# A change to a kernel

A Trainium2 kernel in raw Bass. Each change is traced through the code before it is run; then its result is given, and at the end why.

## The inputs

From the reference program:

~~~python
D_MODEL = 1024
BATCH = 1
SEQ = 256
DEPTH = 2
GRID_W = 64
CTX_LEN = 256
HEAD_DIM = 64
N_SLOTS = D_MODEL // HEAD_DIM
CONV_CH = D_MODEL // 2
CONV_W = 3
NA_HEADS = N_SLOTS // 2
NA_ROWS = 8
NA_COLS = 16
SWA_HEADS = N_SLOTS // 2
SWA_KV_HEADS = max(1, SWA_HEADS // 4)
SWA_WINDOW = 128
BLOCK = 128
DIFF_HEADS = N_SLOTS // 4
D_FF = 256 * math.ceil(8 * D_MODEL / 3 / 256)
N_EXPERTS = 8
TOP_K = 2
D_FF_EXPERT = D_FF // 2
ROPE_THETA = 10000.0
EPS = 1e-6
NEG = -1e30
N_EVEN = (DEPTH + 1) // 2
N_ODD = DEPTH // 2
NA_W = NA_HEADS * HEAD_DIM
EV_Q = 3 * CONV_CH + NA_W
EV_KV = 2 * NA_W
EV_OUT = CONV_CH + NA_W
C_Q = SWA_HEADS * HEAD_DIM
C_KV = SWA_KV_HEADS * HEAD_DIM
D_QK = DIFF_HEADS * 2 * HEAD_DIM
D_V = DIFF_HEADS * 2 * HEAD_DIM
OD_Q = C_Q + D_QK
OD_KV = 2 * C_KV + D_QK + D_V
OD_OUT = C_Q + D_V
NORM_EPS = 1e-6
D_FF_2 = 2816
CONV_CH_2 = 1024
CONV_WIDTH = 31
SSM_D_INNER = 1024
SSM_HEAD_DIM = 64
SSM_HEADS = SSM_D_INNER // SSM_HEAD_DIM
SSM_GROUPS = 2
def setup_inputs(seed=0):
    out = dict(first_inputs(seed))
    for name, value in second_inputs(seed + 1).items():
        if name != "x":
            out[name + "_2"] = value
    return out
def setup_inputs(seed=0):
    import zlib
    import numpy as np
    out = dict(_drawn_inputs(seed))
    spreads = {}
    factors = {'ev_q_g': 8.0,
     'ev_k_g': 8.0,
     'ev_rpb': 8.0,
     'od_cq_g': 8.0,
     'od_ck_g': 8.0,
     'od_sink': 8.0,
     'od_dq_g': 6.592,
     'od_dk_g': 3.808,
     'od_lam_q1': 2.892,
     'od_lam_k2': 4.086,
     'od_subln_g': 3.364,
     'conv_dw_b_2': 2.708,
     'conv_ln_b_2': 5.211,
     'ssm_conv_b_2': 3.173}
    for name, (base, spread) in spreads.items():
        noise = np.random.default_rng([zlib.crc32(name.encode()), seed]).standard_normal(out[name].shape)
        drawn = base * np.exp(spread * noise) if base else spread * noise
        out[name] = jnp.asarray(drawn.astype(out[name].dtype))
    for name, factor in factors.items():
        out[name] = (out[name] * factor).astype(out[name].dtype)
    return out
~~~

## The kernel

This version passes the check below. Parts that the changes do not touch are left out, as marked.

~~~python
from contextlib import ExitStack
import concourse.bass as bass
from concourse import mybir
import numpy as np
F32 = mybir.dt.float32
F32R = mybir.dt.float32r
ACT = mybir.ActivationFunctionType
ALU = mybir.AluOpType
AX = mybir.AxisListType
P = 128
TOK = 256
NT = TOK // P
D = 1024
# ... lines 14 to 35 left out
def twice(count, ahead):
    if count.turn is None:
        return 2 * count.n + ahead
    return count.turn * (2 * count.per) + (2 * count.n + ahead)
# ... lines 40 to 51 left out
        self.eng, self.sem, self.plan, self.key, self.n = eng, sem, plan, key, 0
    def put(self, ins, name=None):
        ins.then_inc(self.sem, 1)
        self.n += 1
        for each in name if isinstance(name, tuple) else (name,):
            if each:
                self.plan["new"][each] = (self.key, self.n)
        return ins
# ... lines 60 to 62 left out
def constants():
# ... lines 64 to 66 left out
    after = (i[:, None] > i[None, :]) * 1.0
# ... lines 68 to 73 left out
    before = np.broadcast_to((e[None, :] < e[:, None]).reshape(1, -1) * 1.0, (P, EXPERTS * EXPERTS))
    iota = np.broadcast_to(np.arange(TOK + 1) * 1.0, (P, TOK + 1))
    base = np.concatenate([ident, upto, after, lat, ctx, before, pick, iota], 1)
# ... lines 77 to 81 left out
    band = np.where(np.abs(key - tok[..., None]) <= 128, 0.0, -1e30)
# ... lines 83 to 97 left out
def program(nc, a, out, plan):
# ... lines 99 to 102 left out
    def sem(name):
        if name not in sems:
            sems[name] = ctx.enter_context(nc.semaphore(name))
        return sems[name]
# ... lines 107 to 122 left out
    ident, upto, after = kb[:, 0:P], kb[:, P:2 * P], kb[:, 2 * P:3 * P]
    pick_lat, pick_ctx = kb[:, 3 * P:4 * P], kb[:, 4 * P:5 * P]
    before = kb[:, 5 * P:5 * P + 64]
# ... lines 126 to 165 left out
    R_O = region("o", pl=([P, NT, OW], F32), pc=([P, NT, OW - OQ], F32), sq=([P, NT, QK], F32),
                 gain=([P, 4, HD], F32), qT=([P, 8, TOK], F32), kT=([P, 6, 2 * TOK], F32),
                 band=([P, NT, TOK], F32R), rope=([P, 2, NT, HD], F32), one=([P, P], F32R),
# ... lines 169 to 175 left out
    R_M = region("m", hhi=([P, FT, TOK], F32R), hlo=([P, FT, TOK], F32R), xmhi=([P, NT, D], F32R),
# ... lines 177 to 185 left out
    psum = [ctx.enter_context(nc.psum_tensor(f"bank{i}", [P, N], F32)) for i in range(8)]
    G, U, O, T = psum[0:2], psum[2:4], psum[4:6], psum[6:8]
# ... lines 188 to 212 left out
    class Load:
        def __init__(self, eng):
            self.eng, self.r = eng, Count()
        def unit(self, src, kt, n):
            slot = self.r.n % RAWS
            if self.r.n >= RAWS:
                self.eng.wait_ge(sem("w_lo"), twice(self.r, 2 - 2 * RAWS))
            to = raw[slot][:, 0:3:2, 0:n] if kt == 2 else raw[slot][:, 0:kt, 0:n]
            self.eng.dma_start(to, src).then_inc(sem(f"raw_in{slot}"), 16)
            self.r.n += 1
        def after(self, name):
            if not plan["dry"]:
                key, n = old[name]
                self.eng.wait_ge(sem(f"{key}_done"), n)
# ... lines 227 to 229 left out
    class Split:
        def __init__(self, eng, high):
            self.eng, self.high = eng, high
            self.r = Count()
            self.used = Count()
            self.total = old.get("units", (0, 10 ** 6))[1]
            self.beside, self.steps, self.tiles_out = None, 0, 0
            self.shapes, self.until = {}, None
        def with_(self, beside):
            self.beside, self.steps = beside, 0
        def half(self, j):
# ... lines 241 to 247 left out
            if self.high:
# ... lines 249 to 253 left out
                if 2 * self.r.n + j >= 4:
                    self.eng.wait_ge(sem("w_used"), twice(self.r, j - 3))
                nc.scalar.activation(whole, part, ACT.Copy).then_inc(sem("w_hi"), 1)
            else:
                self.eng.wait_ge(sem("w_hi"), twice(self.r, j + 1))
                nc.vector.tensor_tensor(wlo[s][:, 0:rows, 0:n], part, whole.bitcast(F32), ALU.subtract)\
                    .then_inc(sem("w_lo"), 1)
        def step(self, between=None):
            ahead = self.until is None or self.r.n < self.until
            if ahead:
                self.half(0)
            self.used.n += 1
            if between:
                self.eng.wait_ge(sem("w_used"), twice(self.used, 0))
                between()
            if ahead:
                self.half(1)
                self.r.n += 1
            if self.beside:
                self.beside(self.steps)
                self.steps += 1
        def last(self, work):
            self.used.n += 1
            work(lambda: self.eng.wait_ge(sem("w_used"), twice(self.used, 0)))
        def late(self, j):
            self.half(j)
            if j == 1:
                self.r.n += 1
        def first(self):
            self.until = None
            for _ in range(2):
                self.half(0)
                self.half(1)
                self.r.n += 1
# ... lines 288 to 295 stand in the diff
                need = self.needs.pop((t, k0), None)
                if need:
                    need()
                tok = slice(t * P, t * P + P)
                for j, (b0, b1) in enumerate(((0, cut), (cut, kt))):
                    s = (2 * self.r.n + j) % 4
                    if t == 0:
                        self.eng.wait_ge(sem("w_lo"), twice(self.r, j + 1))
# ... lines 304 to 309 left out
                    if t == len(banks) - 1:
                        ins.then_inc(sem("w_used"), 1)
# ... lines 312 to 314 left out
        def unit(self, xh, xl, k0, kt, n, banks, start, stop):
            if (0, k0) in self.needs:
                return self.tile_by_tile(xh, xl, k0, kt, n, banks, start, stop)
            cut = 1 if kt == 2 else 2
            for j, (b0, b1) in enumerate(((0, cut), (cut, kt))):
                s = (2 * self.r.n + j) % 4
                self.eng.wait_ge(sem("w_lo"), twice(self.r, j + 1))
                need = self.needs.pop(k0 + b0, None)
# ... lines 323 to 328 stand in the diff
                        wk = k - b0
                        first = start and k == 0
                        last = stop and k == kt - 1
                        nc.tensor.matmul(bank[:, 0:n], xk_h, whi[s][:, wk, 0:n], start=first, stop=False)
# ... lines 333 to 337 left out
                ins.then_inc(sem("w_used"), 1)
            self.r.n += 1
        def tiles_apart(self, xh, xl, n, pairs, ready):
            for t in range(NT):
                ready(t)
                tok = slice(t * P, t * P + P)
                for u, banks in enumerate(pairs):
                    for j in range(2):
                        s = (2 * (self.r.n + u) + j) % 4
                        if t == 0:
                            self.eng.wait_ge(sem("w_lo"), twice(self.r, 2 * u + j + 1))
# ... lines 349 to 353 left out
                        if t == NT - 1:
                            ins.then_inc(sem("w_used"), 1)
# ... lines 356 to 459 left out
    class FfnAct(Ffn):
        def turned_hi(self, n, tile):
            def work():
# ... lines 463 to 473 left out
        def pair(self, n, former, tile, roots=None):
            def silu():
# ... lines 476 to 478 left out
                for t in range(NT):
                    ins = nc.scalar.activation(sg[:, t, 0:n], G[t][:, 0:n], ACT.Silu,
                                               scale=row_root(t) if self.raw else 1.0)
# ... lines 482 to 487 left out
        def down(self, f, post=None):
# ... lines 489 to 498 left out
    class FfnDve(Ffn):
        def turned_lo(self, n, tile):
            def work():
# ... lines 502 to 528 left out
        def down(self, f, post=None):
            ws = widths(f)
            last = len(spans(f // P)) - 1
            for c, banks in enumerate((O, U)):
                def half_of_y():
                    if post:
                        post(c, banks).then_inc(sem("y_done"), 1)
# ... lines 536 to 539 left out
                for n, _ in enumerate(spans(f // P)):
                    if post and c and n == last:
# ... lines 542 to 544 left out
                        def work(done):
# ... lines 546 to 549 left out
                        self.s.last(work)
# ... lines 551 to 555 left out
    def dense(side, post=None, roots=None):
# ... lines 557 to 561 left out
        else:
            side.pair(N, None, 0, roots=roots)
# ... lines 564 to 570 left out
        else:
            side.down(FF, post)
# ... lines 573 to 579 left out
        def after(self, *names):
            for name in names:
                if plan["dry"]:
                    continue
                key, n = old[name]
                self.eng.wait_ge(sem(f"{key}_done"), n)
    def blocks(cols_, order):
        return [b if isinstance(b, tuple) else (b, min(N, cols_ - b)) for b in (order or range(0, cols_, N))]
    def narrow_units(s, k, cols_, order):
        units = [n for _, n in blocks(cols_, order) for _ in range(k // P // 4)]
        s.shapes.update({s.used.n + i: (2, 2, n) for i, n in enumerate(units) if n < N})
    def project_load(ld, w, k, cols_, first=0, extra=None, order=None):
        for i, (c0, n) in enumerate(blocks(cols_, order)):
            ld.columns(w, k, first + c0, n)
            if extra:
                extra(i)
    def project_pe(e, s, xs, cols_, tag, extra=None, order=None, by_tile=False):
        for i, (c, n) in enumerate(blocks(cols_, order)):
            if e.outs.n >= 3:
                e.eng.wait_ge(sem("out_done"), e.outs.n - 2)
            total = sum(k for _, _, k in xs)
            done = 0
            for xh, xl, k in xs:
                for k0 in range(0, k, 4):
                    banks = (G, U, O)[e.outs.n % 3]
                    if by_tile and c + N >= cols_ and done + 4 == total:
                        s.tile_by_tile(xh, xl, k0, 4, n, banks, done == 0, True, "tile_out")
                    else:
                        s.unit(xh, xl, k0, 4, n, banks, done == 0, done + 4 == total)
                    done += 4
# ... lines 610 to 616 stand in the diff
            def take():
                if post:
                    post(c // N, banks)
                    e.eng.sem_inc(sem("out_done"), 1)
                    return
                if roots and i == 0:
                    roots()
                for t in range(NT):
                    ins = nc.scalar.activation(to(t, c, n), banks[t][:, 0:n], ACT.Copy,
                                               scale=scale(t) if scale else 1.0)
                ins.then_inc(sem("out_done"), 1)
            for u in range(k // P // 4):
                if post and c + N >= cols_ and u == k // P // 4 - 1:
# ... lines 630 to 636 stand in the diff
    def project_dve(e, s, k, cols_, extra=None, post=None, order=None):
        narrow_units(s, k, cols_, order)
        for i, (c, n) in enumerate(blocks(cols_, order)):
            banks = (G, U, O)[e.outs.n % 3]
            for u in range(k // P // 4):
                if post and c + N >= cols_ and u == k // P // 4 - 1:
                    s.last(lambda done: post(1, banks, done))
                    continue
                s.step((lambda: post(c // N, banks)) if post and u == k // P // 4 - 1 else None)
            e.outs.n += 1
            if extra:
                extra(i)
    def tiled(dep, t):
        return dep + str(t) if dep.endswith(":h") else dep
    def rms_act(e, src, tag, *deps):
        for t in range(NT):
            e.after(*(tiled(dep, t) for dep in deps))
# ... lines 654 to 669 left out
    def norm_banks(e, projection):
        if projection == "first":
            return [psum[1], psum[5], psum[6], psum[7]]
        if projection == "beside":
            return G + T
        if not projection:
            return U + O
        pairs = [G, U, O]
        pairs.pop(e.outs.n % 3)
        return pairs[0] + pairs[1]
    def norm_act(e, src, tag, scale, shift, *deps, between=None):
        banks = norm_banks(e, norm_kind(tag))
        if tag == "in_e0":
            e.after(*deps)
        else:
            rms_act(e, src, tag, *deps)
        if between:
            between()
        for k in range(KD):
# ... lines 689 to 692 left out
            e.put(nc.scalar.activation(xf[:, k, :], bank, ACT.Identity, bias=bias, scale=scale(k)),
# ... lines 694 to 701 left out
    def norm_dve(e, src, tag, to=None, between=None):
# ... lines 703 to 746 left out
        s.needs[(0, 0)] = lambda: e.after(f"{tag}:x00")
        s.needs[(1, 0)] = second_tile
        s.needs[(0, 4)] = lambda: e.after(f"{tag}:x01")
        s.needs[(1, 4)] = lambda: e.after(f"{tag}:x11")
# ... lines 751 to 823 left out
        for n, (row, to) in enumerate(vec_sums(p)):
# ... lines 825 to 889 left out
    def resid_half_dve(e, hh, tag, outs, c):
        e.after(tag + ":gate")
        e.eng.wait_ge(sem("out_done"), outs + c + 1)
# ... lines 893 to 900 left out
    def resid_scale_dve(e, tag, outs, c):
        e.after(tag + ":gate")
        e.eng.wait_ge(sem("out_done"), outs + c + 1)
# ... lines 904 to 912 left out
    def resid_dve(e, hh, tag, outs=None, banks=GATES):
        e.after(tag + ":gate")
        if outs is not None:
            e.eng.wait_ge(sem("out_done"), outs)
# ... lines 917 to 926 left out
    def side_load(e, dst, src, name):
        e.eng.dma_start(dst, src).then_inc(sem("in_" + name), 16)
# ... lines 929 to 970 left out
    def late(l, st, chunk_, turn_=None):
        chunks, turn_at = LATE[l, st]
        def extra(i):
            for c in chunks.get(i, ()):
                chunk_(c)
            if turn_ and i == turn_at:
                turn_()
        return extra
# ... lines 979 to 987 left out
    def mod_chunk_pe(e, s):
        if e.outs.n >= 3:
            e.eng.wait_ge(sem("out_done"), e.outs.n - 2)
# ... lines 991 to 1002 left out
    def mod_pe(e, s):
        e.after("spad")
        for n, c in enumerate(EARLY):
# ... lines 1006 to 1008 left out
            if n == 1:
                e.eng.wait_ge(sem("out_done"), 2)
# ... lines 1011 to 1015 left out
    def last_early_pe(e):
        e.eng.wait_ge(sem("out_done"), 4)
        e.put(column_products(EARLY_COLS[1], mr, EARLY[2:4]), "mod0:cols1")
        e.after("in_e0:x1")
    def late_pe(e, s, l, st):
        def turn_():
            e.eng.wait_ge(sem("out_done"), e.outs.n - 1)
# ... lines 1023 to 1025 left out
    def mod_chunk_act(e, s, c):
        bank = (G, U, O)[e.outs.n % 3][0]
        part, c0 = c // 2, c * N % D
        to = {0: mr[0:4, c0:c0 + N], 1: mr[0:4, D + c0:D + c0 + N], 2: gates[0:4, 0, c0:c0 + N],
              3: late_rows[0:4, c0:c0 + N], 4: late_rows[0:4, D + c0:D + c0 + N],
              5: gates[0:4, 1, c0:c0 + N]}[part]
        def take():
            nc.scalar.activation(to, bank[0:4, :], ACT.Copy).then_inc(sem("out_done"), 1)
# ... lines 1034 to 1044 left out
    def first_norm_act(e, half):
        banks = norm_banks(e, "first")
        scale, shift = modulated(0, 0, 0)
# ... lines 1048 to 1056 left out
    def mod_columns_dve(e, i, gain, cols_, name, bank=None):
# ... lines 1058 to 1060 left out
        for st in range(2):
# ... lines 1062 to 1081 left out
        for st in range(2):
# ... lines 1083 to 1090 left out
    class Early:
# ... lines 1092 to 1111 left out
        def cut_dve(self, e, s, r):
            e.after(f"{self.tag}:xe{r}")
            e.eng.wait_ge(sem("w_used"), twice(s.used, 0))
# ... lines 1115 to 1127 left out
    def scores_of(it, i):
        bank, n, adds = SC[i % 2], it["n"], it["adds"]
        ins = nc.tensor.matmul(bank[:, 0:n], it["q"], it["k"], start=True, stop=not adds)
        for j, (l_, r_) in enumerate(adds):
            ins = nc.tensor.matmul(bank[:, 0:r_.shape[-1]], l_, r_, start=False, stop=j == len(adds) - 1)
        return ins
# ... lines 1134 to 1142 left out
    def attn_pe(e, base, items, ready, *deps, turn=None, aside=None, tb=None):
        e.after(*deps)
        last = len(items)
        tb = base if tb is None else tb
        def scores(i):
            if ready:
                ready(e, i)
            if i >= 2:
                e.eng.wait_ge(sem("exp_done"), base + i - 1)
            scores_of(items[i], i).then_inc(sem("scores"), 1)
# ... lines 1153 to 1157 left out
        scores(0)
        for i in range(last):
            if i + 1 < last:
                scores(i + 1)
            e.eng.wait_ge(sem("exp_done"), base + i + 1)
# ... lines 1163 to 1172 left out
    def attn_dve(e, base, items, every=None, tb=None):
        tb = base if tb is None else tb
        def take(i):
# ... lines 1176 to 1180 left out
        for i, it in enumerate(items):
            e.eng.wait_ge(sem("scores"), base + i + 1)
            nc.vector.tensor_reduce(negm[:, i:i + 1], SC[i % 2][:, 0:it["n"]], AX.X, ALU.max, negate=True)\
                .then_inc(sem("max_done"), 1)
            if i >= 1:
                take(i - 1)
            if every:
                every(i)
        take(len(items) - 1)
    def attn_act(e, base, items, also=None, tb=None):
        tb = base if tb is None else tb
        for i, it in enumerate(items):
            if also:
                also(i)
            e.eng.wait_ge(sem("max_done"), base + i + 1)
            if i >= 2:
# ... lines 1197 to 1210 stand in the diff
            if items[i].get("o_free"):
                e.after(items[i]["o_free"])
            product_of(items[i], place[i]).then_inc(sem("out_ready"), 1)
        def turn_over(i):
            u = place[i]
            if items[i].get("pair"):
                e.after(f"merged{i}")
            else:
                e.eng.wait_ge(sem("exp_done"), base + i + 1)
# ... lines 1220 to 1233 stand in the diff
                turn_over(i)
                if waiting is not None:
                    outputs(waiting)
                waiting = i
            odd_aside_pe(e, i)
        def last_turn():
# ... lines 1240 to 1246 stand in the diff
            e.eng.wait_ge(sem("scores"), base + i + 1)
            col = negm[:, it["col"]:it["col"] + 1]
            if "floor" in it:
                e.link(nc.vector.tensor_reduce(col, SC[i % 2][:, :], AX.X, ALU.max, negate=True))
# ... lines 1251 to 1259 stand in the diff
            e.eng.wait_ge(sem("prob_turned"), base + u + 1)
            if u >= 2:
# ... lines 1262 to 1268 stand in the diff
            held = i - 4
            if held >= 0:
                if held in place:
                    e.eng.wait_ge(sem("prob_turned"), base + place[held] + 1)
                else:
                    e.after(f"merged{held + 1}")
            c = it["col"]
            nc.scalar.activation(rows4[i % 4], SC[i % 2][:, :], ACT.Exp, bias=negm[:, c:c + 1], accum_out=den[:, c:c + 1])\
                .then_inc(sem("exp_done"), 1)
            if i - 2 in place and "pair" in it:
                take(i - 2)
        take(len(items) - 1)
# ... lines 1281 to 1292 left out
        items = []
# ... lines 1294 to 1308 left out
    EV_ORDER = [c * N for c in (3, 4, 0, 1, 2, 5)]
# ... lines 1310 to 1316 left out
    def even_pool(e):
# ... lines 1318 to 1322 left out
        for hd in range(NA_H):
            if hd >= 2:
                e.eng.wait_ge(sem("scores"), 2 * (hd - 1))
# ... lines 1326 to 1363 left out
    def even_ctx_dve(e, i, outs):
        if i < NT:
            if i == 0:
                e.eng.wait_ge(sem("out_done"), outs)
# ... lines 1368 to 1383 left out
    def even_lat_act(e, i, outs):
# ... lines 1385 to 1390 left out
        if i in (6, 7):
            if i == 6:
                e.eng.wait_ge(sem("out_done"), outs + 3)
            even_squares_act(e, 0, i - 6)
    def even_ctx_act(e, i, outs):
        if i == 4:
            even_q_out(e, 0, T)
        if i == 6:
            e.eng.wait_ge(sem("out_done"), outs + 3)
# ... lines 1400 to 1416 left out
    def even_ctx_pe(e, i):
# ... lines 1418 to 1430 left out
        if i == 4:
            e.after("convT0", "qk_e:1")
            e.put(turn_pairs(T, rows_(1), 2048), "kT_ps1")
            e.eng.wait_ge(sem("out_done"), e.outs.n - 1)
# ... lines 1435 to 1462 left out
    def conv_tile_dve(e, st, b, to=None, gate=None):
        to = xf if to is None else to
# ... lines 1465 to 1482 left out
    def heads_out_dve(e, tag, n_items, base, head_at):
        e.eng.wait_ge(sem("out_ready"), base + n_items)
        e.eng.wait_ge(sem("exp_done"), base + n_items)
# ... lines 1486 to 1505 left out
    pl, pc, sq, gain, qTo, kTo, band, rope, unit_, gcos, gsin, gcol = (
# ... lines 1507 to 1512 left out
    OD_ORDER = ([c * N for c in (0, 1, 4, 2, 3)], [(0, N), (N, N // 2), (N + N // 2, N)])
# ... lines 1514 to 1520 left out
        s.needs[2] = between
# ... lines 1522 to 1529 left out
        s.needs[6] = second_half
# ... lines 1531 to 1536 left out
    def odd_out_act(e, s):
        def take():
            for t in range(NT):
                ins = nc.scalar.activation(y[:, t, 0:N], OUT_BANKS[0][t][:, :], ACT.Copy)
            ins.then_inc(sem("out_done"), 2)
# ... lines 1542 to 1546 left out
    def odd_resid_dve(e, s):
        e.outs.n += 2
        def work(done):
            e.after("res_o:gate")
            e.eng.wait_ge(sem("out_done"), e.outs.n)
# ... lines 1552 to 1567 left out
        items = []
# ... lines 1569 to 1580 left out
        items = []
# ... lines 1582 to 1601 left out
    def diff_merge_dve(e, base, items, i):
        e.eng.wait_ge(sem("exp_done"), base + i + 1)
# ... lines 1604 to 1609 left out
        e.put(nc.vector.scalar_tensor_tensor(out=other, in0=other, scalar=c, in1=own,
                                             op0=ALU.mult, op1=ALU.add), f"merged{i}")
# ... lines 1612 to 1689 left out
    def odd_q_act(e, i, outs):
# ... lines 1691 to 1695 left out
        if i == 4:
            e.eng.wait_ge(sem("out_done"), outs + 2)
            for t in range(NT):
                e.put(nc.scalar.activation(sq[:, t, 0:OQ], pl[:, t, 0:OQ], ACT.Square), f"sq_q{t}")
    def odd_q_dve(e, s, i, outs):
# ... lines 1701 to 1705 left out
        if i == 4:
            e.after("odd tables")
            e.eng.wait_ge(sem("out_done"), outs + 2)
# ... lines 1709 to 1717 left out
    def odd_k_act(e, i, outs):
        if i == 0:
            plan["new"]["lat keys out"] = ("out", outs)
            e.eng.wait_ge(sem("out_done"), outs)
# ... lines 1722 to 1731 left out
        if i == 3:
            e.eng.wait_ge(sem("out_done"), outs + 2)
# ... lines 1734 to 1750 left out
    def odd_k_dve(e, i, outs):
# ... lines 1752 to 1760 left out
        if i == 3:
# ... lines 1762 to 1772 left out
            for t in range(NT):
                odd_twins_dve(e, pc, t, 0, SS_C + 12 * t, twin_ctx, "twin_ctx")
            for t in range(NT):
                odd_scaled_dve(e, pc, t, 4, 8, SS_C + 12 * t + 4, "k_ctx")
# ... lines 1777 to 1791 left out
    def key_banks(last):
        pairs = [G, U, O]
        pairs.pop(last % 3)
        return pairs
    def odd_twins_pe(e):
        twins, _ = key_banks(e.outs.n)
        e.eng.wait_ge(sem("out_done"), e.outs.n)
        e.after("k_lat", "twin_ctx")
        for b in range(2):
            for i, of in enumerate((twin_lat, twin_ctx)):
                for t in range(NT):
                    c = i * TOK + t * P
                    ins = nc.tensor.transpose(twins[b][:, c:c + P], of[:, t, b * P:b * P + P], ident)
        e.put(ins, "ckT_ps")
    def odd_k_pe(e):
        e.after("k_ctx", "qoT1")
        for b in range(4):
            for t in range(NT):
# ... lines 1810 to 1822 stand in the diff
            e.put(nc.scalar.activation(kTo[:, 2 + 2 * b:4 + 2 * b, 0:TOK], halves(T[b][:, :]), ACT.Copy), "dlT")
    def odd_k_take(e):
        e.after("dkT_ps")
        for b in range(2):
# ... lines 1827 to 1843 left out
    def window_out_dve(e, base, items, half):
        own = den[:, eight(half)]
        e.after(f"sink exps{half}")
        e.eng.wait_ge(sem("exp_done"), base + W_LAST[half] + 1)
# ... lines 1848 to 1854 left out
    def odd_aside_pe(e, i):
        if i == 3:
            odd_lat_pe(e)
        if i in W_TURNS:
            b = W_TURNS.index(i)
            e.after(f"att_w:o{b}")
            for k in range(2):
                for t in range(NT):
# ... lines 1863 to 1869 stand in the diff
            window_sinks_act(e, i // 22)
        if i - 3 in W_TURNS:
            b = W_TURNS.index(i - 3)
# ... lines 1873 to 1879 stand in the diff
            lambda_total_dve(e)
        if i in (9, 20):
            window_sinks_dve(e, base, i // 20)
        if i in (11, 24):
            window_out_dve(e, base, items, i // 24)
        if i in (17, 29):
            cut_x(e, "cat_o", (i // 29,), lambda b: f"att_w:oT{b}")
        if i == 27:
            diff_shares_dve(e, base, items, 0)
        if i in (27, 28):
            diff_scale_dve(e, 0, i - 27)
        if i in (30, 31):
            diff_squares_dve(e, 0, i - 30)
# ... lines 1893 to 1917 left out
    def diff_out_dve(e, s, base):
        diff_finish_dve(e, 0)
        diff_shares_dve(e, base, O_ITEMS, 1)
# ... lines 1921 to 1936 left out
    def diff_turn_act(e, half):
        e.after(f"att_d:oT_ps{half}", "sublng")
        e.put(nc.scalar.activation(xf[:, 4 + 2 * half:6 + 2 * half, :].rearrange("p k t -> p (k t)"), psum[4 + half][:, :],
                                   ACT.Identity, scale=sublng[:, 0:1]), f"att_d:oT{2 + half}")
    mhi, mlo, xmhi, xmlo, ohi, olo, sel, selT, mask, kept, turn, order, slot_of, weight, share, ids = R_M.values()
# ... lines 1942 to 1953 left out
        s.until = s.used.n + ahead
# ... lines 1955 to 1958 left out
    def moe_norm_act(e):
        rms_act(e, h, "moe", "res_o:h")
        for t in range(NT):
            e.after(f"moe:xT{t}0")
            for k in range(4):
                to, bank = moe_x(t, k)
                scale, shift = moe_scale(k)
                e.put(nc.scalar.activation(to, bank, ACT.Identity, bias=shift, scale=scale), f"moe:xf{t}{k}")
    def moe_norm_dve(e):
        for t in range(NT):
# ... lines 1969 to 1971 left out
            for k in range(4, KD):
                to, bank = moe_x(t, k)
                scale, shift = moe_scale(k)
# ... lines 1975 to 2082 left out
    def select_pe(e, i):
        banks = G
        e.after(f"sel{i}", "weights0")
        for j in range(wide(i)):
            for t in range(NT):
                mine = sel[:, t, j * P:j * P + P].bitcast(F32)
# ... lines 2089 to 2196 left out
    def experts_act(e, f):
        s = f.s
        def turned_hi(i, n, tile):
            def work():
# ... lines 2201 to 2239 left out
    def experts_dve(e, f):
        s = f.s
        def turned_lo(i, n, tile):
            def work():
# ... lines 2244 to 2301 left out
    def post_act(e, s, tag):
# ... lines 2303 to 2306 left out
        def post(c, banks, done=None):
# ... lines 2308 to 2318 left out
    def post_dve(e, tag, i):
# ... lines 2320 to 2322 left out
        def post(c, banks, done=None):
# ... lines 2324 to 2374 left out
    HY_ORDER = [c * N for c in (2, 3, 0, 1, 6, 7, 8, 4, 5)]
# ... lines 2376 to 2392 left out
    def early_conv_act(e, i, outs):
        if i in (4, 5):
            e.eng.wait_ge(sem("out_done"), outs + 2)
# ... lines 2396 to 2419 left out
    def diagonals_pe(e):
        for k in PE_TILES:
            i = k - PE_TILES[0]
            e.after(f"hpad{k // 2}")
            to = psum[6 + i // 2][:, (i % 2) * TOK:(i % 2) * TOK + TOK]
# ... lines 2425 to 2431 left out
    def xbc_pe(e):
        e.eng.wait_ge(sem("out_done"), e.outs.n)
# ... lines 2434 to 2476 left out
    def early_conv_dve(e, i, outs, taps):
        if i in (6, 8):
# ... lines 2479 to 2481 left out
            e.eng.wait_ge(sem("out_done"), outs + 3 + half)
# ... lines 2483 to 2580 left out
    def early_ssm_act(e):
        e.after("dt abs")
        e.link(nc.scalar.activation(ABS, ABS, ACT.Exp, scale=-1.0))
        e.link(nc.scalar.activation(ABS, ABS, ACT.Ln, bias=onec[:, 0:1]))
        e.link(nc.scalar.activation(srow2[:, 1, :], srow2[:, 1, :], ACT.Exp), "a exp")
        e.eng.wait_ge(sem("out_done"), e.outs.n)
# ... lines 2587 to 2641 left out
    def hyb_out_act(e, s, post):
        s.step()
        first, second = ((G, U, O)[(e.outs.n + c) % 3] for c in range(2))
        def take():
            post(0, first)
            e.eng.sem_inc(sem("out_done"), 1)
# ... lines 2648 to 2651 left out
        e.eng.sem_inc(sem("out_done"), 1)
# ... lines 2653 to 2837 left out
        items = []
# ... lines 2839 to 2862 left out
    def dil_act(e, i):
# ... lines 2864 to 2872 left out
        if i % 2 == 0 and 4 <= i < 4 + 2 * 6:
# ... lines 2874 to 2877 left out
            for b in range(2):
# ... lines 2879 to 2883 left out
                e.put(nc.scalar.activation(odd_rows[r][HD:P, 2 * b * TOK:2 * b * TOK + 2 * TOK], T[b][HD:P, :], ACT.Copy,
                                           scale=HD ** -0.5), f"dilqk{r}")
    def dil_pe(e, i):
        if 1 <= i <= 6:
            r = i - 1
            e.eng.wait_ge(sem("out_done"), e.outs.n - 1)
# ... lines 2890 to 2916 left out
    def merge_low_dve(e, base, t):
        e.eng.wait_ge(sem("exp_done"), base + 24 * (t + 1))
# ... lines 2919 to 2959 left out
    def context_conv_pe(e, s):
# ... lines 2961 to 2967 left out
        s.needs[4], s.needs[6] = hidden_part, gate_part
        def extra(i):
# ... lines 2970 to 2988 left out
    def ff0_pe(e, s):
# ... lines 2990 to 2994 left out
        s.needs[4] = turn_first
        def extra(i):
# ... lines 2997 to 3021 left out
        st = int(x is IN_O0)
# ... lines 3023 to 3036 left out
    O_ITEMS, A_ITEMS = odd_items(), dilated_items()
    ATT0 = [0, 16, 32, 48, 64]
# ... lines 3039 to 3042 left out
    with ctx:
        block = ctx.enter_context(nc.Block())
        @block.sync
        def _(sp):
            ld = Load(sp)
            mod_load(ld, 0, EARLY)
            for st in range(2):
                project_load(ld, a["ev_w_in"][0], D, 6 * N, extra=late(0, st, lambda c: mod_load(ld, 0, (c,))),
                             order=EV_ORDER)
# ... lines 3052 to 3132 left out
        def _(act):
# ... lines 3134 to 3141 left out
            for st in range(2):
                s.with_(lambda i, outs=e.outs.n: (even_lat_act, even_ctx_act)[st](e, i, outs))
                project_act(e, s, D, 6 * N, lambda t, c, n: p_e[:, st, t, c:c + n],
                            late(0, st, lambda c: mod_chunk_act(e, s, c)), order=EV_ORDER)
            s.with_(None)
            for st in range(2):
                def squares(i):
                    if st and i in LATE_HI:
                        s.late(LATE_HI.index(i) % 2)
# ... lines 3151 to 3153 left out
                attn_act(e, ATT0[st], E_ITEMS[st], squares)
                s.until = None
                heads_out_act(e, f"att_e{st}")
                s.with_(lambda i, outs=e.outs.n: (context_conv_act, ff0_act)[st](e, i, outs))
                s.until = None if st else s.r.n + 2
                project_act(e, s, D, D, lambda t, c, n: y[:, t, c:c + n])
# ... lines 3160 to 3163 left out
                    dense_mod_act(e, f, st)
                s.with_(None)
            if on(3):
                act.sem_inc(sem("out_done"), 2)
# ... lines 3168 to 3176 stand in the diff
                    diff_turn_act(e, half)
                odd_out_act(e, s)
            if on(4):
# ... lines 3180 to 3182 left out
            if on(5):
                roots = lambda tag: lambda: e.after(f"{tag}:root0", f"{tag}:root1")
                raw_act(e, s, "a0", "res_m", lambda k: gain_b2(0, 0)[:, k:k + 1], None)
                dense(f, post_act(e, s, "ra0"), roots("a0"))
# ... lines 3187 to 3189 left out
                project_act(e, s, D, HYB - SSM_H, lambda t, c, n: p_h[:, t, c:c + n], scale=row_root,
                            roots=roots("in_h"), order=HY_ORDER)
# ... lines 3192 to 3196 left out
            if on(6):
                for tag, l, g_, of, posted in (("a1", 0, 4, "rh", "proj"), ("b0", 1, 0, "ra1", "ffn")):
                    raw_act(e, s, tag, of, lambda k: gain_b2(l, g_)[:, k:k + 1], posted)
                    dense(f, post_act(e, s, "r" + tag), roots(tag))
                raw_act(e, s, "in_at", "rb0", lambda k: gain_b2(1, 2)[:, k:k + 1], "ffn")
                s.with_(lambda i: dil_act(e, i))
                project_act(e, s, D, QKV, lambda t, c, n: p_a[:, t, c:c + n], scale=row_root, roots=roots("in_at"))
                s.with_(None)
                attn_act(e, ATT0[4], A_ITEMS, lambda i: dil_also_act(e, i), tb=TURNED4)
                merge_act(e, 1)
                dil_turn_act(e, 1, psum[6])
                project_act(e, s, D // 2, D, None, post=post_act(e, s, "rat"))
                raw_act(e, s, "b1", "rat", lambda k: gain_b2(1, 4)[:, k:k + 1], "proj")
                dense(f, post_act(e, s, "rb1"), roots("b1"))
        @block.vector
        def _(dve):
# ... lines 3213 to 3220 left out
            for st in range(2):
# ... lines 3222 to 3225 left out
                project_dve(e, s, D, 6 * N, late(0, st, lambda c: mod_chunk_dve(e, s)), order=EV_ORDER)
                if st == 0:
                    mod_columns_dve(e, 1, gain2(0), "late0:cols", "late0")
            e.eng.wait_ge(sem("out_done"), e.outs.n)
            s.with_(None)
            odd_zeros_dve(e, 1)
            for st, src in enumerate((h, hc)):
                def every(i):
# ... lines 3234 to 3237 left out
                    if st and i in LATE_LO:
                        s.late(LATE_LO.index(i) % 2)
# ... lines 3240 to 3246 left out
                attn_dve(e, ATT0[st], E_ITEMS[st], every=every)
                heads_out_dve(e, f"att_e{st}", 16, ATT0[st], lambda half: slice(half, 7 + half, 2))
                cut_x(e, f"cat_e{st}", range(2, 4), lambda b: f"att_e{st}:oT{b}")
                first_out = e.outs.n
                s.until = None if st else s.r.n + 2
# ... lines 3252 to 3261 left out
                    s.with_(None)
                    resid_dve(e, src, f"res_f{st}")
            if on(3):
# ... lines 3265 to 3273 stand in the diff
                odd_resid_dve(e, s)
            if on(4):
                moe_norm_dve(e)
# ... lines 3277 to 3279 left out
            if on(5):
                roots = lambda tag: lambda: e.after(f"{tag}:root0", f"{tag}:root1")
                raw_dve(e, s, "a0", "res_m", lambda k: gain_b2(0, 0)[:, k:k + 1], None)
                dense(f, post_dve(e, "ra0", 0), roots("a0"))
# ... lines 3284 to 3286 left out
                project_dve(e, s, D, HYB - SSM_H, order=HY_ORDER)
# ... lines 3288 to 3292 left out
            if on(6):
                for i, (tag, l, g_, of, posted) in enumerate((("a1", 0, 4, "rh", "proj"), ("b0", 1, 0, "ra1", "ffn"))):
                    raw_dve(e, s, tag, of, lambda k: gain_b2(l, g_)[:, k:k + 1], posted)
                    dense(f, post_dve(e, "r" + tag, 2 + i), roots(tag))
                raw_dve(e, s, "in_at", "rb0", lambda k: gain_b2(1, 2)[:, k:k + 1], "ffn")
                project_dve(e, s, D, QKV)
                every, raw_take = dil_every(e, ATT0[4])
                attn_dve(e, ATT0[4], A_ITEMS, every=every, tb=TURNED4)
                raw_take(5)
                merge_dve(e, ATT0[4])
                dil_cut_dve(e, 1)
                rat = post_dve(e, "rat", 4)
                project_dve(e, s, D // 2, D, post=lambda c, banks, done=None: rat(c, banks, done) if done
                            else e.link(rat(c, banks)))
                raw_dve(e, s, "b1", "rat", lambda k: gain_b2(1, 4)[:, k:k + 1], "proj")
                dense(f, post_dve(e, "rb1", 5), roots("b1"))
                resid2_dve(e, "rb1", 1, 1)
        @block.tensor
        def _(pe):
# ... lines 3312 to 3317 left out
            for st in range(2):
                follow(e, s, f"in_e{st}")
                if st == 0:
                    s.needs[2] = lambda: last_early_pe(e)
# ... lines 3322 to 3331 left out
            e.eng.wait_ge(sem("out_done"), e.outs.n)
            for st in range(2):
# ... lines 3334 to 3336 left out
                e.eng.wait_ge(sem("out_done"), e.outs.n)
                attn_pe(e, ATT0[st], E_ITEMS[st], ready, f"qT{st}", "kT0", "kT1", "qT1", f"convT{st}", f"convU{st}",
# ... lines 3339 to 3341 left out
                extra = (context_conv_pe, ff0_pe)[st](e, s)
                project_pe(e, s, [(xhi, xlo, KD)], D, f"out_e{st}", extra)
            if on(2):
                e.eng.wait_ge(sem("out_done"), e.outs.n)
# ... lines 3346 to 3349 left out
            if on(3):
                e.outs.n += 2
                e.after("in_o0:xe1")
                for st, n in enumerate((OW, OW - OQ)):
                    follow(e, s, f"in_o{st}")
                    def also(i):
# ... lines 3356 to 3368 stand in the diff
                experts_pe(e, f)
                resid_pe(e, "res_m", None, 1, banks=(psum[0], psum[6]))
            if on(5):
                raw_pe(e, s, "a0", "res_m", None)
# ... lines 3373 to 3380 left out
            if on(6):
# ... lines 3382 to 3386 left out
                e.eng.wait_ge(sem("out_done"), e.outs.n)
                attn_pe(e, ATT0[4], A_ITEMS, lambda e, i: e.after(f"raw{i // 8 - 2}") if i % 8 == 0 and i >= 16
# ... lines 3389 to 3419 left out
~~~

## The check

Each version is built for the chip and then run in the instruction-level simulator with its race detector on. The run must end, and the outputs must be finite and agree with the reference within bounds. A version can fail by a data race, a semaphore race, a deadlock, NaN or inf, wrong values, a read of memory that it has not written, or a refusal by the build. The simulator fills memory that was never written with NaN and refuses most reads of bytes that still belong to an earlier tile.

## Change 1, to the kernel above

~~~diff
--- before.py
+++ after.py
@@ -288,8 +288,10 @@
     class Use:
         def __init__(self, eng):
             self.eng, self.r = eng, Count()
-            self.needs = {}
+            self.needs, self.amid = {}, None
             self.tiles_out = 0
+        def between_tiles(self, work):
+            self.amid = work
         def tile_by_tile(self, xh, xl, k0, kt, n, banks, start, stop, mark=None):
             cut = 1 if kt == 2 else 2
             for t, bank in enumerate(banks):
@@ -323,6 +325,9 @@
                 if need:
                     need()
                 for t, bank in enumerate(banks):
+                    if t and self.amid:
+                        self.amid()
+                        self.amid = None
                     for k in range(b0, b1):
                         tok = slice(t * P, t * P + P)
                         xk_h, xk_l = xh[:, k0 + k, tok], xl[:, k0 + k, tok] if xl is not None else None
@@ -610,7 +615,7 @@
             e.outs.n += 1
             if extra:
                 extra(i)
-    def project_act(e, s, k, cols_, to, extra=None, post=None, order=None, scale=None, roots=None):
+    def project_act(e, s, k, cols_, to, extra=None, post=None, order=None, scale=None, roots=None, held=False):
         narrow_units(s, k, cols_, order)
         for i, (c, n) in enumerate(blocks(cols_, order)):
             banks = (G, U, O)[e.outs.n % 3]
@@ -630,7 +635,8 @@
                     s.last(lambda done: post(1, banks, done))
                     e.eng.sem_inc(sem("out_done"), 1)
                     continue
-                s.step(take if u == k // P // 4 - 1 else None)
+                mine = u == k // P // 4 - 1 and not (held and i == len(blocks(cols_, order)) - 1)
+                s.step(take if mine else None)
             e.outs.n += 1
             if extra:
                 extra(i)
@@ -1197,14 +1203,19 @@
                 e.eng.wait_ge(sem("prob_turned"), tb + i - 1)
             nc.scalar.activation(prob[i % 2][:, 0:it["n"]], SC[i % 2][:, 0:it["n"]], ACT.Exp,
                                  bias=negm[:, i:i + 1], accum_out=den[:, i:i + 1]).then_inc(sem("exp_done"), 1)
-    def odd_attn_pe(e, s, base, items, *deps):
-        e.after(*deps)
+    def odd_first_pe(e, items):
+        odd_twins_pe(e)
+        odd_k_pe(e)
+        e.after("band")
+        for i in range(2):
+            e.after(f"ckT{i}")
+            scores_of(items[i], i).then_inc(sem("scores"), 1)
+    def odd_attn_pe(e, s, base, items):
         last, place = len(items), odd_places(items)
         def scores(i):
             if i == FIRST_PAIR:
                 e.after("dlT", "dkT")
-            if i >= 2:
-                e.eng.wait_ge(sem("exp_done"), base + i - 1)
+            e.eng.wait_ge(sem("exp_done"), base + i - 1)
             scores_of(items[i], i).then_inc(sem("scores"), 1)
         def outputs(i):
             e.eng.wait_ge(sem("probT_done"), base + place[i] + 1)
@@ -1220,14 +1231,12 @@
             if u >= 2:
                 e.eng.wait_ge(sem("probT_done"), base + u - 1)
             turned_over(items[i], u, rows4[i % 4]).then_inc(sem("prob_turned"), 1)
-        scores(0)
-        scores(1)
-        odd_k_pe(e)
-        e.eng.wait_ge(sem("out_done"), e.outs.n)
         waiting = None
         for i in range(last):
             if i + 2 < last:
                 scores(i + 2)
+            if i == 0:
+                e.eng.wait_ge(sem("out_done"), e.outs.n)
             if i == last - 1:
                 break
             if i in place:
@@ -1240,7 +1249,7 @@
             turn_over(last - 1)
             outputs(waiting)
         odd_out_pe(e, s, last_turn, lambda: outputs(last - 1))
-    def odd_attn_dve(e, base, items):
+    def odd_attn_dve(e, s, base, items):
         for i, it in enumerate(items):
             if i >= 1 and items[i - 1].get("pair"):
                 diff_merge_dve(e, base, items, i - 1)
@@ -1251,9 +1260,9 @@
                 nc.vector.tensor_tensor(col, col, it["floor"], ALU.min).then_inc(sem("max_done"), 1)
             else:
                 nc.vector.tensor_reduce(col, SC[i % 2][:, :], AX.X, ALU.max, negate=True).then_inc(sem("max_done"), 1)
-            odd_every_dve(e, base, items, i)
+            odd_every_dve(e, s, base, items, i)
         diff_merge_dve(e, base, items, len(items) - 1)
-    def odd_attn_act(e, base, items):
+    def odd_attn_act(e, s, base, items):
         place = odd_places(items)
         def take(i):
             u = place[i]
@@ -1262,7 +1271,7 @@
                 e.eng.wait_ge(sem("out_ready"), base + u - 1)
             nc.scalar.activation(probT[u % 2], PT[u % 2][:, :], ACT.Copy).then_inc(sem("probT_done"), 1)
         for i, it in enumerate(items):
-            odd_also_act(e, i)
+            odd_also_act(e, s, i)
             if i - 2 in place and "pair" not in it:
                 take(i - 2)
             e.eng.wait_ge(sem("max_done"), base + i + 1)
@@ -1810,13 +1819,17 @@
                 at, c = 256 + b * P, b % 2 * TOK + t * P
                 ins = nc.tensor.transpose(T[b // 2][:, c:c + P], pc[:, t, at:at + P], ident)
         e.put(ins, "dkT_ps")
+    def odd_values_act(e, outs, t):
+        c, n = OD_ORDER[1][-1]
+        return nc.scalar.activation(pc[:, t, c:c + n], (G, U, O)[outs % 3][t][:, 0:n], ACT.Copy)
     def odd_twins_act(e):
         twins, _ = key_banks(e.outs.n)
         e.after("ckT_ps")
         for b in range(2):
             e.put(nc.scalar.activation(kTo[:, b, 0:TOK], twins[b][:, 0:TOK], ACT.Copy))
             e.put(nc.scalar.activation(kTo[:, b, TOK:2 * TOK], twins[b][:, TOK:2 * TOK], ACT.Copy, scale=gcol[:, 0:1]),
-                  "ckT")
+                  f"ckT{b}")
+        e.put(odd_values_act(e, e.outs.n, 0))
     def odd_k_out(e):
         e.after("dlT_ps")
         for b in range(2):
@@ -1863,7 +1876,13 @@
                     at, c = (2 * b + k) * P, k * TOK + t * P
                     ins = nc.tensor.transpose(psum[5 + b][:, c:c + P], hc[:, t, at:at + P], ident)
             e.put(ins, f"att_w:oT_ps{b}")
-    def odd_also_act(e, i):
+    ODD_HI, ODD_LO = (3, 4, 7, 8), (4, 5, 8, 9)
+    def odd_also_act(e, s, i):
+        if i == 2:
+            e.eng.wait_ge(sem("w_used"), twice(s.used, 0))
+            odd_values_act(e, e.outs.n - 1, 1).then_inc(sem("out_done"), 2)
+        if i in ODD_HI:
+            s.late(ODD_HI.index(i) % 2)
         if i == 6:
             odd_k_out(e)
         if i in (10, 22):
@@ -1873,7 +1892,9 @@
             e.after(f"att_w:oT_ps{b}")
             e.put(nc.scalar.activation(xf[:, 2 * b:2 * b + 2, :].rearrange("p k t -> p (k t)"), psum[5 + b][:, :], ACT.Copy),
                   f"att_w:oT{b}")
-    def odd_every_dve(e, base, items, i):
+    def odd_every_dve(e, s, base, items, i):
+        if i in ODD_LO:
+            s.late(ODD_LO.index(i) % 2)
         if i == 1:
             odd_k_take(e)
         if i == 8:
@@ -3168,9 +3189,10 @@
                 e.outs.n += 2
                 for st, (dst, n) in enumerate(((pl, OW), (pc, OW - OQ))):
                     s.with_(lambda i, outs=e.outs.n: (odd_q_act, odd_k_act)[st](e, i, outs))
-                    project_act(e, s, D, n, lambda t, c, w: dst[:, t, c:c + w], order=OD_ORDER[st])
+                    s.until = s.used.n + 2 * len(OD_ORDER[1]) if st else None
+                    project_act(e, s, D, n, lambda t, c, w: dst[:, t, c:c + w], order=OD_ORDER[st], held=st == 1)
                 s.with_(None)
-                odd_attn_act(e, ATT0[2], O_ITEMS)
+                odd_attn_act(e, s, ATT0[2], O_ITEMS)
                 expert_shapes(s, 4)
                 for half in range(2):
                     s.step()
@@ -3265,9 +3287,10 @@
                 e.outs.n += 2
                 for st, n in enumerate((OW, OW - OQ)):
                     s.with_(lambda i, outs=e.outs.n: odd_k_dve(e, i, outs) if st else odd_q_dve(e, s, i, outs))
+                    s.until = s.used.n + 2 * len(OD_ORDER[1]) if st else None
                     project_dve(e, s, D, n, order=OD_ORDER[st])
                 s.with_(None)
-                odd_attn_dve(e, ATT0[2], O_ITEMS)
+                odd_attn_dve(e, s, ATT0[2], O_ITEMS)
                 expert_shapes(s, 4)
                 diff_out_dve(e, s, ATT0[2])
                 s.step()
@@ -3356,13 +3379,13 @@
                         if st:
                             odd_q_pe(e, i)
                             if i == 1:
-                                s.needs[6] = lambda: odd_twins_pe(e)
+                                s.needs[6] = lambda: s.between_tiles(lambda: odd_first_pe(e, O_ITEMS))
                         elif i == 0:
                             pe.wait_ge(sem("y_done"), f.ys.n)
                         elif i in (2, 3):
                             IN_O1.turn_pe(e, i - 2)
                     project_pe(e, s, [(xhi, xlo, KD)], n, f"in_o{st}", also, OD_ORDER[st])
-                odd_attn_pe(e, s, ATT0[2], O_ITEMS, "ckT", "band")
+                odd_attn_pe(e, s, ATT0[2], O_ITEMS)
                 odd_resid_pe(e, s)
             if on(4):
                 router_pe(e)
~~~

### Trace

1. The hunks, in order.
 - `Use` gains `amid` and `between_tiles`; `unit` runs `amid` once, before tile 1 of a half-unit.
 - `project_act` gains `held`, which drops the last block's `take` and so its `out_done` increment.
 - `odd_first_pe` takes the twins, the key transposes and scores 0 and 1 out of `odd_attn_pe`. The wait on `out_done` moves to `i == 0`.
 - `odd_attn_act` and `odd_attn_dve` pass `s` on.
 - `odd_values_act` copies one tile of the last block into `pc`. `odd_twins_act` names `ckT0` and `ckT1` and copies tile 0.
 - `odd_also_act` copies tile 1 at `i == 2` and increments `out_done` by 2. `ODD_HI` and `ODD_LO` run `s.late`.
 - Both streams set `s.until`, and `needs[6]` now calls `between_tiles`.

2. When does `amid` run? `also(1)` runs after the second of three blocks and sets `needs[6]`. In the last block, `k0 = 4`, `kt = 4`, `cut = 2`, so `j = 1` pops `k0 + b0 = 6`. `amid` is then set; at `t = 0` it is skipped, and at `t = 1` it runs. Tile 0 has all its matmuls by then, because `b1 = kt`. `w_used` for this half comes after tile 1, so a wait on it covers both tiles. The hook fires exactly once.

3. Does ACT read tile 0 too early? `odd_twins_act` waits `ckT_ps`, put on transposes issued after tile 0's last matmul. The Trainium skill's TensorE page says MATMULs complete in program order, and a PE transpose is a MATMUL in transpose mode. Tile 0 is therefore finished. Its bank differs from tile 1's, so PE writing tile 1 does not meet that read. The bank index uses `e.outs.n` inside the step, before the increment, and `e.outs.n - 1` later; both name the last block.

4. Can PE hang inside the half-unit? It waits `out_done`, `k_lat`, `twin_ctx`, `k_ctx`, `qoT1`, `band`, `ckT0` and `ckT1`. DVE's steps in this projection have no `between`, and ACT's last step now has none either, so neither waits on the last unit's `w_used` before its beside work. The printed DVE line puts `k_ctx` at `i == 3`. The callers of `odd_twins_act` and the ACT source of `qoT1` are left out; no printed line makes a cycle.

5. Do scores 0 and 1 hit a bank in use? They wait `ckT0` and `ckT1`, ACT's reads of each twin bank, in turn. The definition of `SC` is left out, so its overlap with the current pair cannot be formed; no finding rests on it.

6. The split counts. Let U be `s.used.n` at the start of the context projection, with `r.n = U + 2`. `until = U + 6`: steps 0 to 3 run ahead, and `r.n` ends at U+6, `used.n` at U+6. The late calls give `j` = 0, 1, 0, 1 on ACT at items 3, 4, 7, 8 and on DVE at 4, 5, 8, 9, so both reach U+8. Does a stale `until` then stop all later prefetch? `expert_shapes(s, 4)` follows at once as in the earlier version, and the printed `s.until = s.used.n + ahead` stands in the left-out neighbourhood where it may belong; the argument 4 would make `until` U+10. That the assignment is in that function is not printed, so this stays unproved but is no finding.

7. Order around the moved copy. ACT at `i = 2` waits `w_used` at all used units, then copies tile 1. PE after `odd_first_pe` goes on to tile 1's matmuls and increments `w_used`, then `scores(2)` waits `exp_done` at `base + 1`. ACT has issued exps 0 and 1 before `i = 2`, so that wait is met. PE's `out_done` wait precedes `turn_over(0)`, and ACT's `i = 2` needs no `prob_turned`: `held = -2`. No cycle here.

8. Is the amount on `out_done` right? The ordinary block runs `ins.then_inc(sem("out_done"), 1)` once, on the last of its two tile copies. `held` removes exactly one such increment. The replacement is `odd_values_act(e, e.outs.n - 1, 1).then_inc(sem("out_done"), 2)`; tile 0's copy goes through `e.put`, on another semaphore. ACT, DVE and PE each add 1 to `outs.n` for the block. With n the count after this block, the semaphore goes from n-1 to n+1.

9. Is the extra one paid back? `act.sem_inc(sem("out_done"), 2)` matches the printed `e.outs.n += 2` on entering stage 3. `odd_out_act` adds 2 and `odd_resid_dve` counts 2. Its wait is n+2, the semaphore stands at n+1 before the copy and n+3 after, so that wait still holds. No printed increment is reduced. From here on, `out_done` stays one above the count of finished blocks.

10. What does that release early? In the hybrid projection, let outs be the count at its start, so the semaphore reads outs+1. `early_conv_act` at steps 4 and 5 waits `outs + 2`: it is met once block 0 is copied, not block 1. `early_conv_dve` at 6 waits `outs + 3`, met after block 1 rather than block 2. `early_ssm_act` and `xbc_pe` wait `e.outs.n`, met before the last counted copy ends. `project_pe` waits `e.outs.n - 2` before reusing a bank pair, met one block short.

11. Could something else order these? The weight chain `w_used`, `w_hi`, `w_lo` puts some copies before later PE units: a block's third predecessor is copied in an ACT step before the halves it needs. That may cover the bank reuse. It does not cover a wait on the final counted block, which has no later half of its own to pass through. There a consumer on another engine may read projection rows while ACT is still writing them. On ACT itself, the wait was the guard for a read of the engine's own just-written rows; the Trainium skill's PSUM page says the queue is strict FIFO, but issue order is not completion.

12. Weighing. The mid-unit copy and the late splits hold on the printed lines. The increment of 2 is wrong on every schedule, and the waits of step 10 no longer prove the copy they name. All printed increments come from ACT in order, so a semaphore race is less likely than unordered accesses; an over-count cannot by itself starve a wait. The forecast is a data race in the hybrid stage, with stale values behind it.

Verdict before the run: it fails with a data race (chance of passing: 9 in 100).

### Result

The version failed with a data race.

~~~text
RaceCondition: Single-core race (core 0)
READ(h_p) without proper synchronization with prior op WRITE(h_p) which is Activation instruction #1185, but this READ is only synchronized with Activation instructions through #1179.
Prior Instruction I-4693 : ACT Activation wait:S[w_used]>=664 out=[dt.float32@h_p_set+1536:[[9248, 128], [1, 512]]] in=[dt.float32@bank4_set:[[512, 128], [1, 512]], 0, dt.float32@ss_set+92:[[96, 128], [1, 1]], 0] func=ActivationFunctionType.Copy 
Current Instruction I-4707 : ACT Activation wait:S[out_done]>=42 out=[dt.float32@h_p_set+1024:[[9248, 128], [1, 1024]]] in=[dt.float32@h_p_set+1024:[[9248, 128], [1, 1024]], 0, 1, 0] func=ActivationFunctionType.Sigmoid  update:S[act_done]++1
~~~

## Trying a fix

Steps 8 to 10 found this fault. The prior write, Activation #1185 behind `w_used` 664, fills `h_p` at column 1536; the Sigmoid's wait for 42, likely `outs + 2` in `early_conv_act`, is met one copied block early. The amount 2 in `odd_also_act` must be 1.

~~~diff
--- before.py
+++ after.py
@@ -1881,5 +1881,5 @@
         if i == 2:
             e.eng.wait_ge(sem("w_used"), twice(s.used, 0))
-            odd_values_act(e, e.outs.n - 1, 1).then_inc(sem("out_done"), 2)
+            odd_values_act(e, e.outs.n - 1, 1).then_inc(sem("out_done"), 1)
         if i in ODD_HI:
             s.late(ODD_HI.index(i) % 2)
~~~

The held block now adds one to `out_done`, as the three streams count it, so later waits name the copy they mean. PE's wait at `i == 0` needs n, and the copy raises n-1 to n; `odd_resid_dve` needs n+2, and `odd_out_act` supplies it. A wait that leaned on the surplus could starve, but none printed does. A fault later than the reported read could still show. Chance of passing: 91 in 100.

The patched version passed the check.

The run confirms the amount on `out_done`; the patched version was not run on a chip. The patch cures the fault: every later wait counts the same blocks as `outs.n` again. It gives up no part of the change, since the mid-unit hook, the twin copies and the late splits stay. The printed lines show no second place with this surplus. The link to `early_conv_act`, whose Sigmoid line is left out, rested on its printed wait.

## Why change 1 failed

The rule comes from the code's own counting: a wait on `out_done` proves the copy it names by count as long as no increment runs ahead of `outs.n`. A surplus need not break every wait: as step 9 shows, the wait for n+2 still held because the next increment was 2. Before the change, `take` added one on the last tile copy of the block.

Whether this ACT pair harms a chip is unclear: the VectorE page measures stale same-engine reads for other pairs, one of them a ScalarE accumulator output used as the next `scale`. The surplus also loosens cross-engine waits (not run).

The trace in hindsight. Steps 8 to 10 decided it, and the run of the patched version bears them out. Step 11 named ACT's read of its own rows, the pair reported, though it put another engine's consumer first.

Step 1 errs and step 7 claims more than it showed; neither bears on the verdict. Step 1 says that the twins came out of `odd_attn_pe`; the diff shows that they came from the old `s.needs[6] = lambda: odd_twins_pe(e)`. Step 7 says that ACT's `i = 2` needs no `prob_turned`, but it looked only at `held`: `take(0)` runs in the same turn and waits on `prob_turned` if item 0 is in `place` and item 2 has no `pair`. The copy in `odd_also_act` comes before that wait, so the finding of no cycle stands.

Step 5 left `SC` open, and steps 4 and 6 rested partly on left-out lines. The patched version keeps the mid-unit hook, the twin copies and the late splits and passes, so the check found no fault there. Step 11's weight-chain cover for bank reuse stayed a guess, which neither result settles.

To carry over. When a change moves the last copy of a block and its semaphore increment elsewhere, check that the amount removed equals the amount put back, or that the counts of the waiters change by the same difference, and carry any surplus to later stages whose waits are computed from the same block count.
